# A change to a kernel

A Trainium2 kernel in Tile for eight cores. Each change is traced through the code before it is run; then its result is given, and at the end why.

## The inputs

From the reference program:

~~~python
D_MODEL = 1024
BATCH = 1
SEQ = 1024
DEPTH = 1
CTX_LEN = 256
GRID_W = 64
FOURIER_GROUPS = 4
FOURIER_GROUP_DIM = 128
FOURIER_WIDTH = FOURIER_GROUPS * FOURIER_GROUP_DIM
MLA_HEADS = 8
QK_NOPE_DIM = 64
QK_ROPE_DIM = 32
V_HEAD_DIM = 64
Q_LORA_RANK = 256
KV_LORA_RANK = 128
MIX_WIDTH = FOURIER_WIDTH + MLA_HEADS * V_HEAD_DIM
KV_COL = FOURIER_WIDTH + Q_LORA_RANK
IN_WIDTH = FOURIER_WIDTH + Q_LORA_RANK + KV_LORA_RANK + QK_ROPE_DIM
D_FF = -(-8 * D_MODEL // (3 * 256)) * 256
ROPE_BASE = 10000.0
NORM_EPS = 1e-6
Q_BLOCK = 128
kernel_name = "hybrid_fnet_mla_dit_block"
_drawn_inputs = setup_float32
def setup_float32(seed: int = 0) -> dict:
    key = jax.random.key(0)
    ks = jax.random.split(key, 20)
    f32 = jnp.float32
    def w(k, shape, fan_in):
        return jax.random.normal(k, shape, f32) * fan_in ** -0.5
    def gain(k, shape):
        return 1.0 + 0.1 * jax.random.normal(k, shape, f32)
    return {
        "x": jax.random.normal(ks[0], (BATCH, SEQ, D_MODEL), f32),
        "c": jax.random.normal(ks[1], (BATCH, D_MODEL), f32),
        "ctx": jax.random.normal(ks[2], (BATCH, CTX_LEN, D_MODEL), f32),
        "c_ctx": jax.random.normal(ks[3], (D_MODEL,), f32),
        "w_ada": w(ks[4], (DEPTH, D_MODEL, 6 * D_MODEL), D_MODEL),
        "b_ada": 0.02 * jax.random.normal(ks[5], (DEPTH, 6 * D_MODEL), f32),
        "g_pre_mix": gain(ks[6], (DEPTH, D_MODEL)),
        "g_post_mix": gain(ks[7], (DEPTH, D_MODEL)),
        "g_pre_ffn": gain(ks[8], (DEPTH, D_MODEL)),
        "g_post_ffn": gain(ks[9], (DEPTH, D_MODEL)),
        "w_in": w(ks[10], (DEPTH, D_MODEL, IN_WIDTH), D_MODEL),
        "g_q_a": gain(ks[11], (DEPTH, Q_LORA_RANK)),
        "w_q_b": w(ks[12], (DEPTH, Q_LORA_RANK, MLA_HEADS * (QK_NOPE_DIM + QK_ROPE_DIM)), Q_LORA_RANK),
        "g_kv_a": gain(ks[13], (DEPTH, KV_LORA_RANK)),
        "w_kv_b": w(ks[14], (DEPTH, KV_LORA_RANK, MLA_HEADS * (QK_NOPE_DIM + V_HEAD_DIM)), KV_LORA_RANK),
        "w_fourier": w(ks[15], (DEPTH, FOURIER_GROUPS, FOURIER_GROUP_DIM, FOURIER_GROUP_DIM), FOURIER_GROUP_DIM),
        "w_out": w(ks[16], (DEPTH, MIX_WIDTH, D_MODEL), MIX_WIDTH),
        "w_gate": w(ks[17], (DEPTH, D_MODEL, D_FF), D_MODEL),
        "w_up": w(ks[18], (DEPTH, D_MODEL, D_FF), D_MODEL),
        "w_down": w(ks[19], (DEPTH, D_FF, D_MODEL), D_FF),
    }
def setup_float32(seed=0):
    import zlib
    import numpy as np
    out = dict(_drawn_inputs(seed))
    spreads = {}
    factors = {'ctx': 4.186, 'g_q_a': 8.0}
    for name, (base, spread) in spreads.items():
        noise = np.random.default_rng([zlib.crc32(name.encode()), seed]).standard_normal(out[name].shape)
        drawn = base * np.exp(spread * noise) if base else spread * noise
        out[name] = __import__('jax').numpy.asarray(drawn.astype(out[name].dtype))
    for name, factor in factors.items():
        out[name] = (out[name] * factor).astype(out[name].dtype)
    return out
def setup_inputs():
    return {k: jnp.asarray(v).astype(jnp.bfloat16) for k, v in setup_float32(0).items()}
~~~

## The kernel

This version passes the check below.

~~~python
import math
from contextlib import ExitStack
import numpy as np
import ml_dtypes
import concourse.bass as bass
from concourse import mybir
from concourse.libnrt import PhysicalAddress, get_dma_mask_from_physical, logical_to_physical_core_id
BF = mybir.dt.bfloat16
F32 = mybir.dt.float32
ACT = mybir.ActivationFunctionType
ALU = mybir.AluOpType
AX = mybir.AxisListType
ALL = ("core_a", "core_b", "hbm")
RG = [list(range(8))]
EPS = 1e-6
T, D, F = 1024, 1024, 2816
KT = 8
NF = F // 256
def input_shard_spec():
    return {
        "x": (None, ALL, None),
        "c": (None, ALL),
        "c_ctx": (ALL,),
        "w_ada": (None, ALL, None),
        "ctx": (None, ALL, None),
        "w_kv_b": (None, None, ALL),
        "w_gate": (None, None, "hbm"),
        "w_up": (None, None, "hbm"),
        "w_down": (None, "hbm", None),
    }
def _tables():
    bf = ml_dtypes.bfloat16
    t = np.arange(T)
    ang = 2 * np.pi * ((t[:, None] * t[None, :]) % T) / T
    cs = np.cos(ang) / math.sqrt(T)
    sn = np.sin(ang) / math.sqrt(T)
    dft = np.zeros((8, 128, 4, 2, 2, 64), np.float32)
    for r in range(8):
        for k in range(4):
            for par in range(2):
                tau = slice(r * 128 + par, (r + 1) * 128, 2)
                dft[r, :, k, par, 0] = cs[k * 128:(k + 1) * 128, tau]
                dft[r, :, k, par, 1] = sn[k * 128:(k + 1) * 128, tau]
    c = np.arange(128)
    ac = 2 * np.pi * ((c[:, None] * c[None, :]) % 128) / 128
    cdft = np.concatenate([np.cos(ac), -np.sin(ac)], axis=1) / math.sqrt(128)
    half = 8
    inv = 10000.0 ** (-np.arange(half, dtype=np.float64) / half)
    row, col = t // 64, t % 64
    ar, acol = row[:, None] * inv[None], col[:, None] * inv[None]
    cos32 = np.concatenate([np.cos(ar), np.cos(ar), np.cos(acol), np.cos(acol)], 1)
    sin32 = np.concatenate([-np.sin(ar), np.sin(ar), -np.sin(acol), np.sin(acol)], 1)
    rope = np.concatenate([cos32, sin32], 1).reshape(8, 128, 64).astype(np.float32)
    ident = np.eye(128, dtype=np.float32)
    idd = np.zeros((128, 32), np.float32)
    idd[np.arange(64), np.arange(64) % 32] = 1.0
    consts = np.concatenate([ident, -ident, cdft, idd], axis=1)
    return (dft.reshape(8, 128, 1024).astype(bf), consts.astype(bf), rope)
def _phys(arm, r):
    return logical_to_physical_core_id(arm.logical - arm.logical % 8 + r, arm.node_id_4, trn_type="TRN2")
def _route(arm, r):
    ph = _phys(arm, r)
    pa = PhysicalAddress.from_phys(ph)
    return dict(pid=pa.pnc, routing_id=pa.rid, dma_engine_mask=get_dma_mask_from_physical(arm.pa.phys, ph))
def _engines(arm, src, dst):
    return bin(get_dma_mask_from_physical(_phys(arm, src), _phys(arm, dst))).count("1")
def kernel(tc, ins, outs):
    nc = tc.nc
    out = outs[0]
    V, S, G, P, SY = nc.vector, nc.scalar, nc.gpsimd, nc.tensor, nc.sync
    ET = mybir.EngineType
    dft_np, const_np, rope_np = _tables()
    dft_d = nc.inline_tensor(dft_np, name="dft_tab")
    const_d = nc.inline_tensor(const_np, name="const_tab")
    rope_d = nc.inline_tensor(rope_np, name="rope_tab")
    stack = ExitStack()
    sp = stack.enter_context(tc.sbuf_pool(name="sb", bufs=1))
    ps = stack.enter_context(tc.psum_pool(name="ps", bufs=1))
    def sb(shape, dt, name, **k):
        return sp.tile(shape, dt, name=name, **k)
    def psB(name, dt=F32):
        return ps.tile([128, 512 if dt == F32 else 1024], dt, name=name, tag="B", bufs=8)
    def flat(ap):
        return ap.rearrange("p a b -> p (a b)")
    cin = sb([128, 2], BF, "cin")
    rowsB = sb([59, 128], BF, "rowsB")
    rowsC = sb([24, 128], BF, "rowsC")
    consts = sb([128, 544], BF, "consts")
    ident, nident, cdft, idd = consts[:, 0:128], consts[:, 128:256], consts[:, 256:512], consts[0:64, 512:544]
    x_sb = sb([128, D], BF, "x_sb")
    ctx_sb = sb([64, D], BF, "ctx_sb")
    a1 = sb([128, 2048], BF, "a1", tag="tmp")
    a2 = sb([128, 4096], BF, "a2", tag="w8a")
    w_qkv = [sb([128, 4, 416], BF, f"w_qkv{i}") for i in range(2)]
    w_u = sb([128, KT, 512], BF, "w_u", tag="w8b")
    wq = sb([128, 2, 768], BF, "wq")
    wkv = sb([128, 128], BF, "wkv")
    rope = sb([128, 64], F32, "rope")
    dft = sb([128, 4, 256], BF, "dft")
    wf = sb([128, 4, 128], BF, "wf")
    wout = [sb([128, 4, D], BF, f"wout{i}") for i in range(2)]
    GCH = [(0, 4), (4, 4), (8, 3)]
    gate = [sb([128, KT, n * 128], BF, f"gate{f}") for f, n in GCH]
    up = [sb([128, KT, n * 128], BF, f"up{f}") for f, n in GCH]
    DCH = [(0, 4), (4, 4), (8, 3)]
    modall = sb([128, 9, 32], F32, "modall")
    kvT = sb([128, 8, 160], BF, "kvT")
    K = sb([128, 1280], BF, "K")
    Q = sb([128, T], BF, "Q")
    U = sb([128, 8, 512], BF, "U")
    m8 = sb([128, 9, 32], F32, "m8")
    attn = sb([128, 8, 64], BF, "attn")
    h2P = sb([128, KT, 128], BF, "h2P")
    yrecv = sb([128, D], BF, "yrecv")
    o_all = sb([128, 7, D], BF, "o_all")
    st = sb([128, 32], F32, "st")
    cols = sb([128, 83], F32, "cols")
    Vt = sb([128, 10, 65], BF, "Vt")
    mhalf = sb([128, 1], F32, "mhalf")
    phalf = sb([128, 1], F32, "phalf")
    wz = sb([128, 512], BF, "wz")
    ones = sb([128, 1], BF, "ones")
    V.memset(wz[:], 0.0)
    V.memset(st[:], 1.0)
    G.memset(mhalf[:], -0.5)
    G.memset(phalf[:], 0.5)
    G.memset(ones[:], 1.0)
    G.memset(Vt[:, :, 64:65], 1.0)
    G.memset(K[96:128, :], 0.0)
    G.memset(K[96:97, :], 1.0)
    G.memset(Q[96:128, :], 0.0)
    stack.enter_context(tc.manual_schedule(engines=None))
    w_ada, b_ada = ins["w_ada"], ins["b_ada"]
    wi = ins["w_in"][0].rearrange("(k p) c -> p k c", p=128)
    def rows(eng, dst, r0, n, src):
        eng.dma_start(out=dst[r0:r0 + n, :], in_=src.rearrange("(k p) -> k p", p=128))
    th = sb([128, 2], F32, "th")
    SY.dma_start(out=cin[:, 0:1], in_=ins["c"][0].rearrange("(p o) -> p o", o=1))
    S.dma_start(out=cin[:, 1:2], in_=ins["c_ctx"].rearrange("(p o) -> p o", o=1))
    SY.dma_start(out=a1[:], in_=w_ada[0, :, 0:2048])
    S.dma_start(out=x_sb[:], in_=ins["x"][0])
    S.activation(th[:], st[:, 30:32], ACT.Exp)
    rows(SY, rowsB, 0, 48, b_ada[0])
    rows(SY, rowsB, 48, 8, ins["g_pre_mix"][0])
    rows(SY, rowsB, 56, 1, ins["g_kv_a"][0])
    rows(SY, rowsB, 57, 2, ins["g_q_a"][0])
    for h in range(2):
        SY.dma_start(out=ctx_sb[32 * h:32 * h + 32, :], in_=ins["ctx"][0])
    SY.dma_start(out=consts[:], in_=const_d[:, :])
    SY.dma_start(out=w_qkv[0][:, 0:2, :], in_=wi[:, 0:2, 512:928])
    cc_stack = ExitStack()
    cc = cc_stack.enter_context(tc.collective(
        replica_groups=RG,
        shared_outs=[modall[:, 0:8, :], kvT[:], K[64:96, :], Q[0:96, :], U[:], m8[:, 0:8, :], attn[:], h2P[:], yrecv[:], o_all[:]],
        sems=14))
    (s_mod, s_kv, s_q, s_u, s_m8, s_at, s_h2, s_y, *s_o) = cc.sems
    def warm(n):
        pw = psB("pw")
        for _ in range(n):
            P.matmul(pw[:], lhsT=wz[:, 0:128], rhs=wz[:], start=True, stop=True)
    xh = sb([128, D], BF, "xh", tag="xh")
    ch = sb([64, D], BF, "ch")
    warm(8)
    S.activation(th[:], cin[:], ACT.Exp, scale=-1.0)
    V.tensor_scalar(th[:], th[:], 1.0, None, ALU.add)
    hc = sb([128, 2], F32, "hc")
    V.reciprocal(hc[:], th[:])
    sil = sb([128, 2], BF, "sil")
    V.tensor_tensor(sil[:], hc[:], cin[:], ALU.mult)
    pm1 = psB("pm1")
    for j in range(16):
        P.matmul(pm1[:, j * 2:j * 2 + 2], lhsT=a1[:, j * 128:(j + 1) * 128], rhs=sil[:], start=True, stop=True)
    mod1 = sb([128, 32], F32, "mod1")
    V.tensor_copy(mod1[:], pm1[:, 0:32])
    S.copy(w_qkv[0][0:1, 2, 0:1], mod1[0:1, 0:1])
    i_mod = cc.remote_dma_broadcast_einops(modall[:, 0:8, :], mod1[:], remote_sem=s_mod, repeat="R p c -> S p R c")
    warm(4)
    prB = psB("prB", BF)
    P.transpose(prB[:, 0:59], rowsB[:], ident[0:59, 0:59])
    warm(4)
    V.tensor_tensor_reduce(out=xh[:, 0:512], in0=x_sb[:, 0:512], in1=x_sb[:, 0:512], scale=1.0 / D, scalar=EPS, op0=ALU.mult,
                           op1=ALU.add, accum_out=st[:, 0:1])
    S.activation(xh[:, 512:1024], x_sb[:, 512:1024], ACT.Square, scale=D ** -0.5, accum_out=st[:, 10:11])
    G.tensor_scalar(st[:, 0:1], st[:, 0:1], st[:, 10:11], None, ALU.add)
    G.tensor_tensor(st[:, 1:2], st[:, 0:1], mhalf[:], ALU.pow)
    V.tensor_copy(cols[:, 0:59], prB[:, 0:59])
    g_pre, g_kv, g_q = cols[:, 48:56], cols[:, 56:57], cols[:, 57:59]
    V.tensor_copy(modall[:, 8, :].rearrange("p (j c) -> p j c", c=2), cols[:, 0:16].unsqueeze(2).to_broadcast([128, 16, 2]))
    V.tensor_tensor_reduce(out=ch[:, 0:256], in0=ctx_sb[:, 0:256], in1=ctx_sb[:, 0:256], scale=1.0 / D, scalar=EPS, op0=ALU.mult,
                           op1=ALU.add, accum_out=st[0:64, 2:3])
    SY.dma_start(out=w_qkv[0][:, 2:4, :], in_=wi[:, 2:4, 512:928])
    for h in range(2):
        SY.dma_start(out=w_qkv[1][:, 2 * h:2 * h + 2, :], in_=wi[:, 4 + 2 * h:6 + 2 * h, 512:928])
    pid = SY.partition_id()
    SY.dma_start(out=rope[:], in_=rope_d[bass.ds(pid, 1), :, :].rearrange("o p c -> p (o c)"))
    SY.dma_start(out=wq[:], in_=ins["w_q_b"][0].rearrange("(k p) c -> p k c", p=128))
    SY.dma_start(out=wkv[:], in_=ins["w_kv_b"][0])
    for h in range(2):
        SY.dma_start(out=w_u[:, 4 * h:4 * h + 4, :], in_=wi[:, 4 * h:4 * h + 4, 0:512])
    SY.dma_start(out=a2[:, 0:1024], in_=w_ada[0, :, 2048:3072])
    rows(SY, rowsC, 0, 8, ins["g_pre_ffn"][0])
    rows(SY, rowsC, 8, 8, ins["g_post_mix"][0])
    rows(SY, rowsC, 16, 8, ins["g_post_ffn"][0])
    S.activation(ch[:, 256:1024], ctx_sb[:, 256:1024], ACT.Square, scale=D ** -0.5, accum_out=st[0:64, 11:12])
    G.tensor_scalar(st[0:64, 3:4], st[0:64, 2:3], st[0:64, 11:12], None, ALU.add)
    G.tensor_tensor(st[0:64, 3:4], st[0:64, 3:4], mhalf[0:64, :], ALU.pow)
    V.tensor_scalar(xh[:, 0:512], x_sb[:, 0:512], st[:, 1:2], None, ALU.mult)
    S.activation(xh[:, 512:1024], x_sb[:, 512:1024], ACT.Copy, scale=st[:, 1:2])
    xT = sb([128, KT, 128], BF, "xT", tag="xT")
    cT = sb([128, KT, 32], BF, "cT")
    pxt = [psB("pxt", BF) for _ in range(2)]
    for k in range(8):
        P.transpose(pxt[k // 4][:, (k % 4) * 128:(k % 4 + 1) * 128], xh[:, k * 128:(k + 1) * 128], ident)
    S.copy(flat(xT[:, 0:4, :]), pxt[0][:, 0:512])
    warm(1)
    cc.wait_inc(s_mod, i_mod, acquire=[modall[:, 0:8, :]])
    mods = sb([128, 16, 2], F32, "mods")
    V.tensor_reduce(flat(mods[:]), modall[:].rearrange("p r c -> p c r"), AX.X, ALU.add)
    Ac = sb([128, 8, 2], F32, "Ac")
    V.scalar_tensor_tensor(Ac[:], mods[:, 8:16, :], 1.0, g_pre.unsqueeze(2).to_broadcast([128, 8, 2]), ALU.add, ALU.mult)
    V.tensor_copy(flat(xT[:, 4:8, :]), pxt[1][:, 0:512])
    dc = sb([64, 32], BF, "dc")
    dcf = sb([64, 32], F32, "dcf")
    G.tensor_scalar(dcf[:], idd, st[0:64, 3:4], None, ALU.mult)
    G.tensor_copy(dc[:], dcf[:])
    G.tensor_tensor(dc[32:64, :], dcf[32:64, :], dc[32:64, :], ALU.subtract)
    hT = sb([128, KT, 128], BF, "hT", tag="hT")
    hcT = sb([128, KT, 32], BF, "hcT")
    hcf = sb([128, KT, 32], F32, "hcf")
    HORD = (3, 0, 4, 1, 5, 6, 2, 7)
    for k in HORD:
        if k < 3:
            S.activation(hT[:, k, :], xT[:, k, :], ACT.Identity, bias=mods[:, k, 0:1], scale=Ac[:, k, 0:1])
        else:
            V.tensor_scalar(hT[:, k, :], xT[:, k, :], Ac[:, k, 0:1], mods[:, k, 0:1], ALU.mult, ALU.add)
    pct, pkv, pkc, pqa = psB("pct"), psB("pkv"), psB("pkc"), [psB("pqa") for _ in range(2)]
    for n, k in enumerate(HORD):
        if n == 2:
            for k2 in range(KT):
                P.matmul(pct[:, k2 * 32:(k2 + 1) * 32], lhsT=ctx_sb[:, k2 * 128:(k2 + 1) * 128], rhs=dc[:], start=True, stop=True)
        w = w_qkv[k // 4][:, k % 4, :]
        P.matmul(pkv[:, 0:160], lhsT=hT[:, k, :], rhs=w[:, 256:416], start=(n == 0), stop=(n == 7))
        for c in range(2):
            P.matmul(pqa[c][:, 0:128], lhsT=w[:, c * 128:(c + 1) * 128], rhs=hT[:, k, :], start=(n == 0), stop=(n == 7))
    S.copy(flat(cT[:]), pct[:, 0:256])
    KS = [slice(4 * h, 4 * h + 4) for h in range(2)]
    for ks in KS:
        V.tensor_tensor(hcf[:, ks, :], cT[:, ks, :], Ac[:, ks, 1:2].to_broadcast([128, 4, 32]), ALU.mult)
    for ks in KS:
        V.tensor_tensor(hcT[:, ks, :], hcf[:, ks, :], mods[:, ks, 1:2].to_broadcast([128, 4, 32]), ALU.add)
    for k in range(8):
        P.matmul(pkc[0:32, 0:160], lhsT=hcT[:, k, :], rhs=w_qkv[k // 4][:, k % 4, 256:416], start=(k == 0), stop=(k == KT - 1))
    kvn = sb([128, 160], BF, "kvn")
    kvc = sb([32, 160], BF, "kvc")
    qaT = sb([128, 2, 128], BF, "qaT")
    sqq = sb([128, 2, 128], BF, "sqq")
    jq = sb([128, 512], F32, "jq", tag="jq")
    S.activation(jq[:, 0:128], pkv[:, 0:128], ACT.Square, scale=128 ** -0.5, accum_out=st[:, 4:5])
    V.tensor_scalar(qaT[:, 0, :], pqa[0][:, 0:128], g_q[:, 0:1], None, ALU.mult)
    V.tensor_scalar(qaT[:, 1, :], pqa[1][:, 0:128], g_q[:, 1:2], None, ALU.mult)
    S.activation(sqq[:, 0, :], pqa[0][:, 0:128], ACT.Square)
    S.activation(sqq[:, 1, :], pqa[1][:, 0:128], ACT.Square)
    S.activation(jq[0:32, 128:256], pkc[0:32, 0:128], ACT.Square, scale=128 ** -0.5, accum_out=st[0:32, 5:6])
    S.copy(kvc[:, 128:160], pkc[0:32, 128:160])
    G.tensor_scalar(st[:, 6:7], st[:, 4:5], EPS, None, ALU.add)
    G.tensor_tensor(st[:, 6:7], st[:, 6:7], mhalf[:], ALU.pow)
    cosb, sinb = rope[:, 0:32], rope[:, 32:64]
    t1 = sb([128, 32], F32, "t1")
    t2 = sb([128, 2, 2, 8], F32, "t2")
    kr4 = pkv[:, 128:160].rearrange("p (a h e) -> p a h e", a=2, h=2)
    sn4 = sinb.rearrange("p (a h e) -> p a h e", a=2, h=2)
    V.tensor_tensor(t1[:], pkv[:, 128:160], cosb, ALU.mult)
    V.tensor_tensor(t2[:, :, 0, :], kr4[:, :, 1, :], sn4[:, :, 0, :], ALU.mult)
    V.tensor_tensor(t2[:, :, 1, :], kr4[:, :, 0, :], sn4[:, :, 1, :], ALU.mult)
    V.tensor_tensor(kvn[:, 128:160], t1[:], t2[:].rearrange("p a h e -> p (a h e)"), ALU.add)
    S.activation(kvn[:, 0:128], pkv[:, 0:128], ACT.Copy, scale=st[:, 6:7])
    mine_kv = sb([128, 160], BF, "mine_kv")
    mine_kr = sb([96, 160], BF, "mine_kr")
    wq3 = wq[:].rearrange("p k (h c) -> p k h c", c=96)
    pqr, pss, pt, ptr, pqn = psB("pqr"), psB("pss"), psB("pt", BF), psB("ptr", BF), psB("pqn")
    for k in range(2):
        P.matmul(pqr[:, 0:256], lhsT=qaT[:, k, :], rhs=wq3[:, k, :, 64:96], start=(k == 0), stop=(k == 1))
    for c in range(2):
        P.matmul(pss[:, 0:1], lhsT=sqq[:, c, :], rhs=ones[:], start=(c == 0), stop=(c == 1))
    P.transpose(ptr[64:96, 0:128], kvn[:, 128:160], ident)
    P.transpose(ptr[64:96, 128:160], kvc[:, 128:160], ident[0:32, 0:32])
    S.copy(mine_kr[64:96, :], ptr[64:96, 0:160])
    V.tensor_scalar(st[0:32, 7:8], st[0:32, 5:6], EPS, None, ALU.add)
    G.tensor_tensor(st[0:32, 7:8], st[0:32, 7:8], mhalf[0:32, :], ALU.pow)
    S.activation(kvc[:, 0:128], pkc[0:32, 0:128], ACT.Copy, scale=st[0:32, 7:8])
    for k in range(2):
        P.matmul(pqn[:], lhsT=qaT[:, k, :], rhs=wq3[:, k, :, 0:64], start=(k == 0), stop=(k == 1))
    P.transpose(pt[:, 0:128], kvn[:, 0:128], ident)
    P.transpose(pt[:, 128:160], kvc[:, 0:128], ident[0:32, 0:32])
    qs = sb([128, 8, 96], BF, "qs")
    qt1 = sb([128, 8, 32], F32, "qt1")
    qt2 = sb([128, 8, 2, 2, 8], F32, "qt2")
    qs1 = sb([128, 8, 32], F32, "qs1")
    rq = st[:, 9:10]
    pr3 = pqr[:, 0:256].rearrange("p (h c) -> p h c", c=32)
    V.tensor_scalar(st[:, 8:9], pss[:, 0:1], 1.0 / 256, EPS, ALU.mult, ALU.add)
    G.tensor_tensor(st[:, 9:10], st[:, 8:9], mhalf[:], ALU.pow)
    V.tensor_tensor(qt1[:], pr3, rope[:, 0:32].unsqueeze(1).to_broadcast([128, 8, 32]), ALU.mult)
    sn5 = rope[:, 32:64].rearrange("p (a b e) -> p a b e", a=2, b=2)
    q5 = pr3.rearrange("p h (a b e) -> p h a b e", a=2, b=2)
    for b in range(2):
        V.tensor_tensor(qt2[:, :, :, b, :], q5[:, :, :, 1 - b, :],
                        sn5[:, :, b, :].unsqueeze(1).to_broadcast([128, 8, 2, 8]), ALU.mult)
    V.tensor_tensor(qs1[:], qt1[:], qt2[:].rearrange("p h a b e -> p h (a b e)"), ALU.add)
    V.tensor_scalar(mine_kv[:], pt[:, 0:160], g_kv, None, ALU.mult)
    V.tensor_scalar(qs[:, :, 64:96], qs1[:], rq, None, ALU.mult)
    S.activation(qs[:, :, 0:64], pqn[:].rearrange("p (h c) -> p h c", c=64), ACT.Copy, scale=rq)
    i_kv = cc.remote_dma_broadcast_einops(K[64:96, :].rearrange("p (r c) -> p r c", r=8), mine_kr[64:96, :],
                                          remote_sem=s_kv, repeat="R p c -> S p R c")
    i_kv += cc.remote_dma_broadcast_einops(kvT[:], mine_kv[:], remote_sem=s_kv, repeat="R p c -> S p R c")
    pu = psB("pu")
    def u_mm(ks):
        for k in ks:
            P.matmul(pu[:], lhsT=hT[:, k, :], rhs=w_u[:, k, :], start=(k == 0), stop=(k == KT - 1))
    u_mm(range(3))
    mine_q = sb([96, 8, 128], BF, "mine_q")
    for h0, nh, eng in ((0, 3, V.tensor_copy), (3, 3, S.copy), (6, 2, V.tensor_copy)):
        pqt = psB("pqt", BF)
        for h in range(nh):
            P.transpose(pqt[0:96, h * 128:(h + 1) * 128], qs[:, h0 + h, :], ident)
        eng(flat(mine_q[:, h0:h0 + nh, :]), pqt[0:96, 0:nh * 128])
    u_mm(range(3, 8))
    i_q = cc.remote_dma_broadcast_einops(Q[0:96, :].rearrange("p (r c) -> p r c", r=8), mine_q[:],
                                         remote_sem=s_q, rearrange="R p S c -> S p R c")
    wo = ins["w_out"][0].rearrange("(k p) c -> p k c", p=128)
    wg = ins["w_gate"][0].rearrange("(k p) c -> p k c", p=128)
    wu = ins["w_up"][0].rearrange("(k p) c -> p k c", p=128)
    wd = ins["w_down"][0].rearrange("(k p) c -> p k c", p=128)
    def load_gu(i):
        f, n = GCH[i]
        SY.dma_start(out=gate[i][:], in_=wg[:, :, f * 128:(f + n) * 128])
        SY.dma_start(out=up[i][:], in_=wu[:, :, f * 128:(f + n) * 128])
    G.tensor_copy(wf[0:1, 0, 0:1], mine_q[0:1, 7, 0:1])
    G.tensor_copy(m8[:, 8, :], cols[:, 16:48])
    G.tensor_scalar(m8[:, 8, 16:24], m8[:, 8, 16:24], 1.0, None, ALU.add)
    SY.dma_start(out=wf[:], in_=ins["w_fourier"][0].rearrange("g c d -> c g d"))
    SY.dma_start(out=a2[:, 1024:4096], in_=w_ada[0, :, 3072:6144])
    mine_u = sb([128, 512], BF, "mine_u")
    S.copy(mine_u[:], pu[:])
    i_u = cc.remote_dma_broadcast_einops(U[:], mine_u[:], remote_sem=s_u, repeat="R p c -> S p R c")
    S.copy(dft[0:1, 0, 0:1], mine_u[0:1, 0:1])
    SY.dma_start(out=dft[:], in_=dft_d[bass.ds(pid, 1), :, :].rearrange("o p (k c) -> p (o k) c", c=256))
    SY.dma_start(out=wout[0][:], in_=wo[:, 0:4, :])
    cc.wait_inc(s_kv, i_kv, acquire=[kvT[:], K[64:96, :]])
    kflat = flat(kvT[:])
    pka, pkb, pkc2 = psB("pka"), psB("pkb"), psB("pkc2")
    for pk_, o, n in ((pka, 0, 512), (pkb, 512, 512), (pkc2, 1024, 256)):
        P.matmul(pk_[0:64, 0:n], lhsT=wkv[:, 0:64], rhs=kflat[:, o:o + n], start=True, stop=True)
    V.tensor_copy(K[0:64, 0:64], pka[0:64, 0:64])
    V.tensor_copy(K[0:64, 64:512], pka[0:64, 64:512])
    S.copy(K[0:64, 512:1024], pkb[0:64, :])
    S.copy(K[0:64, 1024:1280], pkc2[0:64, 0:256])
    mdft = sb([128, 4, 256], BF, "mdft")
    fA = sb([128, 4, 256], BF, "fA")
    mixT = sb([128, KT, 128], BF, "mixT")
    f_evac = []
    def f_weights(g2):
        pmc = psB("pmc")[:, 0:512]
        for gg in range(2):
            for q in range(2):
                P.matmul(pmc[:, gg * 256 + q * 128:gg * 256 + (q + 1) * 128], lhsT=cdft[:, q * 128:(q + 1) * 128],
                         rhs=wf[:, g2 * 2 + gg, :], start=True, stop=True)
        f_evac.append((mdft[:, g2 * 2:g2 * 2 + 2, :], pmc))
    pfs = {}
    fs = sb([128, 2, 4, 512], BF, "fs", tag="w8b")
    def f_fold(par, r):
        V.tensor_tensor(fs[:, par, r, :], U[:, r, :], U[:, r + 4, :], (ALU.add, ALU.subtract)[par])
    def f_copy(g):
        V.tensor_copy(fA[:, g, :].rearrange("p (q i par) -> p par q i", q=2, par=2),
                      pfs[g][:, 0:256].rearrange("p (par q i) -> p par q i", q=2, par=2))
    def f_time(g):
        pfs[g] = psB("pf")
        for par in range(2):
            for r in range(4):
                P.matmul(pfs[g][:, par * 128:(par + 1) * 128], lhsT=fs[:, par, r, g * 128:(g + 1) * 128],
                         rhs=dft[:, r, par * 128:(par + 1) * 128], start=(r == 0), stop=(r == 3))
    def f_chan(h):
        pf2 = psB("pf2")
        for g in range(2 * h, 2 * h + 2):
            for q in range(2):
                P.matmul(pf2[:, (g % 2) * 128:(g % 2 + 1) * 128], lhsT=mdft[:, g, q * 128:(q + 1) * 128],
                         rhs=fA[:, g, q * 128:(q + 1) * 128], start=(q == 0), stop=(q == 1))
        (S.copy, V.tensor_copy)[h](flat(mixT[:, 2 * h:2 * h + 2, :]), pf2[:, 0:256])
    cc.wait_inc(s_q, i_q, acquire=[Q[0:96, :]])
    sc = (64 + 32) ** -0.5
    mxb = sb([128, 8], BF, "mxb")
    rec = sb([128, 8], F32, "rec")
    mine_at = sb([128, 8, 64], BF, "mine_at")
    SHIFT, SAFE, NQ = 72.0, 146.0, T
    ksq = sb([96, 1280], BF, "ksq")
    qsq = sb([96, T], BF, "qsq")
    G.tensor_tensor(ksq[:], K[0:96, :], K[0:96, :], ALU.mult)
    G.tensor_tensor(qsq[:], Q[0:96, :], Q[0:96, :], ALU.mult)
    def sub_max(g):
        psub = psB("psub")
        for i in range(4):
            P.matmul(psub[:, i * 64:(i + 1) * 64], lhsT=Q[:, (4 * g + i) * 128:(4 * g + i + 1) * 128], rhs=K[:, 0:64],
                     start=True, stop=True)
        V.tensor_reduce(mxb[:, 4 * g:4 * g + 4], psub[:, 0:256].rearrange("p (t c) -> p t c", t=4), AX.X, ALU.max)
    def sub_row(g):
        for h in range(2):
            pmr = psB("pmr")
            for i in range(2):
                t = 4 * g + 2 * h + i
                P.matmul(pmr[96:128, i * 128:(i + 1) * 128], lhsT=mxb[:, t:t + 1].to_broadcast([128, 32]), rhs=nident,
                         start=True, stop=True, tile_position=(0, 96))
            o = g * 512 + h * 256
            if h or g:
                V.tensor_scalar(Q[96:128, o:o + 256], pmr[96:128, 0:256], -SHIFT / sc, None, ALU.add)
            else:
                S.activation(Q[96:128, o:o + 256], pmr[96:128, 0:256], ACT.Copy, bias=-SHIFT / sc)
    Gm = sb([128, D], BF, "Gm")
    Gf = sb([128, D], BF, "Gf")
    HS = [slice(n * 512, (n + 1) * 512) for n in range(2)]
    def g_mm(i, n):
        pg = psB("pg")
        for b in range(4):
            j = i * 4 + n * 4 + b
            P.matmul(pg[:, b * 128:(b + 1) * 128], lhsT=gcol[:, j:j + 1].to_broadcast([128, 128]), rhs=ident, start=True, stop=True)
        return pg
    fpos, fpes = {}, {}
    def fast_st(g, j):
        pst = psB("pst")
        P.matmul(pst[:], lhsT=K[:, j * 128:(j + 1) * 128], rhs=Q[:, g * 512:(g + 1) * 512], start=True, stop=True)
        pe = sb([128, 512], BF, "pexp", bufs=6)
        S.activation(pe[:], pst[:], ACT.Exp, scale=sc)
        fpes[(g, j)] = pe
    def fast_pv(g, j):
        if j == 0:
            fpos[g] = psB("po")
        for i in range(4):
            P.matmul(fpos[g][:, i * 65:(i + 1) * 65], lhsT=fpes[(g, j)][:, i * 128:(i + 1) * 128], rhs=Vt[:, j, :],
                     start=(j == 0 and i == 0), stop=(j == 9), skip_group_check=True)
    def fast_finish(g):
        po3 = fpos[g][:, 0:260].rearrange("p (h c) -> p h c", c=65)
        V.reciprocal(rec[:, 4 * g:4 * g + 4], po3[:, :, 64])
        V.tensor_tensor(mine_at[:, 4 * g:4 * g + 4, :], po3[:, :, 0:64],
                        rec[:, 4 * g:4 * g + 4].unsqueeze(2).to_broadcast([128, 4, 64]), ALU.mult)
    def fast(g, seq):
        for it in seq.split():
            (fast_st if it[0] == "J" else fast_pv)(g, int(it[1]))
    sub_max(0)
    sub_max(1)
    pv = [psB("pv0"), psB("pv1")]
    for j in range(10):
        P.matmul(pv[j // 8][:, (j % 8) * 64:(j % 8 + 1) * 64], lhsT=kflat[:, j * 128:(j + 1) * 128], rhs=wkv[:, 64:128],
                 start=(j % 8 == 0), stop=True, skip_group_check=True)
    S.copy(Vt[:, 0:8, 0:64], pv[0][:].rearrange("p (j c) -> p j c", c=64))
    S.copy(Vt[:, 8:10, 0:64], pv[1][:, 0:128].rearrange("p (j c) -> p j c", c=64))
    pm2 = psB("pm2")
    for j in range(8):
        P.matmul(pm2[:, j:j + 1], lhsT=a2[:, j * 128:(j + 1) * 128], rhs=sil[:, 0:1], start=True, stop=True)
    mod2 = sb([128, 32], F32, "mod2")
    sub_row(0)
    sub_row(1)
    V.tensor_copy(mod2[:, 0:8], pm2[:, 0:8])
    fast(0, "J0 J1")
    f_weights(0)
    f_weights(1)
    for dst, src in f_evac:
        V.tensor_copy(flat(dst), src[:])
    fast(0, "J2 J3 P0 J4 P1 J5 P2 J6 P3")
    fast(0, "J7 P4 J8 P5")
    prC = psB("prC", BF)
    P.transpose(prC[:, 0:24], rowsC[:], ident[0:24, 0:24])
    V.tensor_copy(cols[:, 59:83], prC[:, 0:24])
    g_pf, g_pm, g_po = (cols[:, 59 + 8 * i:67 + 8 * i] for i in range(3))
    pn = psB("pn")
    for j in range(10):
        P.matmul(pn[:, j:j + 1], lhsT=ksq[:, j * 128:(j + 1) * 128], rhs=ones[0:96, :], start=True, stop=True)
    for t in range(8):
        P.matmul(pn[:, 16 + t:17 + t], lhsT=qsq[:, t * 128:(t + 1) * 128], rhs=ones[0:96, :], start=True, stop=True)
    kx = sb([128, 1], BF, "kx")
    kmax = sb([128, 1], F32, "kmax")
    w1 = sb([128, 8], F32, "w1")
    w2 = sb([128, 8], F32, "w2")
    okb = sb([128, 2, 8], F32, "okb")
    cnt = sb([128, 1], F32, "cnt")
    cntb = sb([128, 1], BF, "cntb")
    flag = sb([1, 1], mybir.dt.int32, "flag")
    V.tensor_reduce(kmax[:], pn[:, 0:10], AX.X, ALU.max)
    V.tensor_scalar(kx[:], kmax[:], 1.02, None, ALU.mult)
    V.tensor_scalar(w1[:], mxb[:], SAFE / sc, None, ALU.add)
    V.tensor_tensor(w2[:], w1[:], w1[:], ALU.mult)
    V.tensor_scalar(okb[:, 0, :], w1[:], 0.0, None, ALU.is_ge)
    fast(0, "J9 P6")
    fast(1, "J0")
    fast(0, "P7")
    pk = psB("pk")
    P.matmul(pk[:, 0:128], lhsT=kx[:].to_broadcast([128, 128]), rhs=ident, start=True, stop=True)
    V.tensor_reduce(kmax[:], pk[:, 0:128], AX.X, ALU.max)
    V.tensor_scalar(w1[:], pn[:, 16:24], kmax[:], None, ALU.mult)
    V.tensor_tensor(okb[:, 1, :], w1[:], w2[:], ALU.is_le)
    V.tensor_tensor(w1[:], okb[:, 0, :], okb[:, 1, :], ALU.mult)
    V.tensor_reduce(cnt[:], w1[:], AX.X, ALU.add)
    V.tensor_copy(cntb[:], cnt[:])
    fast(1, "J1")
    fast(0, "P8")
    fast(1, "J2")
    fast(0, "P9")
    fast_finish(0)
    fast(1, "J3 P0")
    pm2b = psB("pm2b")
    for j in range(24):
        P.matmul(pm2b[:, j:j + 1], lhsT=a2[:, 1024 + j * 128:1152 + j * 128], rhs=sil[:, 0:1], start=True, stop=True)
    V.tensor_copy(mod2[:, 8:32], pm2b[:, 0:24])
    i_m8 = cc.remote_dma_broadcast_einops(m8[:, 0:8, :], mod2[:], remote_sem=s_m8, repeat="R p c -> S p R c")
    S.copy(wout[1][0:1, 0, 0:1], mod2[0:1, 0:1])
    SY.dma_start(out=wout[1][:], in_=wo[:, 4:8, :])
    pc = psB("pc")
    P.matmul(pc[0:1, 0:1], lhsT=cntb[:], rhs=ones[:], start=True, stop=True)
    V.tensor_copy(flag[:], pc[0:1, 0:1])
    cc.wait_inc(s_u, i_u, acquire=[U[:]])
    for i in range(6):
        f_fold(i % 2, i // 2)
    cc.wait_inc(s_m8, i_m8, acquire=[m8[:, 0:8, :]])
    mods2 = sb([128, 32], F32, "mods2")
    V.tensor_reduce(mods2[:], m8[:].rearrange("p r c -> p c r"), AX.X, ALU.add)
    gcol = sb([128, 16], BF, "gcol")
    G.tensor_tensor(gcol[:, 0:8], mods2[:, 0:8], g_pm, ALU.mult)
    G.tensor_tensor(gcol[:, 8:16], mods2[:, 24:32], g_po, ALU.mult)
    Bf = mods2[:, 8:16]
    Af = sb([128, 8], F32, "Af")
    G.tensor_tensor(Af[:], mods2[:, 16:24], g_pf, ALU.mult)
    for i in range(6, 8):
        f_fold(i % 2, i // 2)
    fast(1, "J4 P1 J5 P2 J6 P3")
    fast(1, "J7 P4")
    fast(1, "J8 P5 J9 P6 P7")
    pgm = [g_mm(0, 0)]
    fast(1, "P8")
    pgm.append(g_mm(0, 1))
    fast(1, "P9")
    fast_finish(1)
    for n in range(2):
        S.copy(Gm[:, HS[n]], pgm[n][:])
    okv = nc.values_load(flag[0:1, 0:1], min_val=0, max_val=1024)
    for g in range(4):
        f_time(g)
    with tc.If(okv < NQ):
        mxs = sb([128, 2, 3], F32, "mxs")
        fb = [psB("fb") for _ in range(4)]
        with tc.For_i(0, 4) as g:
            qg = bass.ds(g * 256, 256)
            for t in range(2):
                qq = Q[0:96, bass.ds(g * 256 + t * 128, 128)]
                for i, (o, n) in enumerate(((0, 512), (512, 512), (1024, 256))):
                    P.matmul(fb[i][:, 0:n], lhsT=qq, rhs=K[0:96, o:o + n], start=True, stop=True)
                    V.tensor_reduce(mxs[:, t, i:i + 1], fb[i][:, 0:n], AX.X, ALU.max)
            V.tensor_reduce(mxb[:, 0:2], mxs[:], AX.X, ALU.max)
            for t in range(2):
                P.matmul(fb[2][96:128, t * 128:(t + 1) * 128], lhsT=mxb[:, t:t + 1].to_broadcast([128, 32]), rhs=nident,
                         start=True, stop=True, tile_position=(0, 96))
            S.copy(Q[96:128, qg], fb[2][96:128, 0:256])
            for j in range(10):
                P.matmul(fb[j % 2][:, 0:256], lhsT=K[:, j * 128:(j + 1) * 128], rhs=Q[:, qg], start=True, stop=True)
                pe = sb([128, 512], BF, "pexp", bufs=6)
                S.activation(pe[:, 0:256], fb[j % 2][:, 0:256], ACT.Exp, scale=sc)
                for i in range(2):
                    P.matmul(fb[3][:, i * 65:(i + 1) * 65], lhsT=pe[:, i * 128:(i + 1) * 128], rhs=Vt[:, j, :],
                             start=(j == 0 and i == 0), stop=(j == 9), skip_group_check=True)
            po3 = fb[3][:, 0:130].rearrange("p (h c) -> p h c", c=65)
            V.reciprocal(rec[:, 0:2], po3[:, :, 64])
            V.tensor_tensor(mine_at[:, bass.ds(g * 2, 2), :], po3[:, :, 0:64],
                            rec[:, 0:2].unsqueeze(2).to_broadcast([128, 2, 64]), ALU.mult)
    i_at = cc.remote_dma_broadcast_einops(attn[:], mine_at[:], remote_sem=s_at, rearrange="R p S c -> S p R c")
    S.copy(gate[0][0:1, 0, 0:1], mine_at[0:1, 7, 0:1])
    for i in (0, 1):
        load_gu(i)
    for g in range(4):
        f_copy(g)
    f_chan(0)
    cc.wait_inc(s_at, i_at, acquire=[attn[:]])
    for h in range(2):
        pat = psB("pat", BF)
        for i in range(2):
            P.transpose(pat[:, i * 128:(i + 1) * 128], flat(attn[:, 4 * h + 2 * i:4 * h + 2 * i + 2, :]), ident)
        V.tensor_copy(flat(mixT[:, 4 + 2 * h:6 + 2 * h, :]), pat[:, 0:256])
    f_chan(1)
    x1 = sb([128, D], F32, "x1")
    ygb = sb([128, 2 * D], BF, "ygb", tag="tmp")
    xh2 = sb([128, D], BF, "xh2", tag="xh")
    jk = sb([128, 512], F32, "jk", tag="jq")
    jq2 = sb([128, 320], BF, "jq2")
    sm = sb([128, 20], F32, "sm")
    YS = [slice(a, b) for a, b in ((0, 320), (320, 640), (640, 896), (896, 1024))]
    ss, ca, sh, wc, qv, rm, fl = (sm[:, i:i + 1] for i in range(12, 19))
    def sc_(i):
        return sm[:, i:i + 1]
    for n in range(4):
        w = YS[n].stop - YS[n].start
        py = psB("py")[:, 0:w]
        for k in (4, 5, 6, 7, 0, 1, 2, 3):
            P.matmul(py, lhsT=mixT[:, k, :], rhs=wout[k // 4][:, k % 4, YS[n]], start=(k == 4), stop=(k == 3))
        def yg_sq(m):
            wm = YS[m].stop - YS[m].start
            S.activation(jq2[:, 0:wm], ygb[:, YS[m]], ACT.Square, scale=D ** -0.5, accum_out=sc_(4 + m))
        def yg_x(m):
            V.tensor_tensor_reduce(out=xh2[:, YS[m]], in0=ygb[:, YS[m]], in1=x_sb[:, YS[m]], scale=2.0 / D,
                                   scalar=sc_(7 + m) if m else 0.0, op0=ALU.mult, op1=ALU.add, accum_out=sc_(8 + m))
        def y_sq():
            S.activation(jk[:, 0:w], py, ACT.Square, scale=D ** -0.5, accum_out=sc_(n))
        if n > 1:
            y_sq()
        V.tensor_tensor(ygb[:, YS[n]], py, Gm[:, YS[n]], ALU.mult)
        if n < 2:
            y_sq()
            yg_x(n)
        if n == 0:
            yg_sq(0)
        if n == 1:
            G.tensor_scalar(ss, sc_(0), EPS, sc_(1), ALU.add, ALU.add)
        if n > 1:
            G.tensor_scalar(ss, sc_(n), ss, None, ALU.add)
    yg_x(2)
    V.tensor_scalar(wc, ss, st[:, 0:1], None, ALU.mult)
    V.tensor_scalar(fl, ss, EPS, None, ALU.mult)
    yg_x(3)
    for n in range(1, 4):
        yg_sq(n)
    G.tensor_tensor(sh, ss, phalf[:], ALU.pow)
    G.tensor_scalar(qv, sh, sc_(11), wc, ALU.mult, ALU.add)
    V.tensor_reduce(ca, sm[:, 4:8], AX.X, ALU.add)
    G.tensor_scalar(qv, qv, ca, fl, ALU.add, ALU.max)
    G.tensor_tensor(qv, qv, mhalf[:], ALU.pow)
    G.tensor_tensor(rm, ss, mhalf[:], ALU.pow)
    warm(4)
    pgf = [g_mm(2, 0), g_mm(2, 1)]
    warm(5)
    xy = sb([128, D], BF, "xy", tag="xh")
    for n in range(2):
        V.scalar_tensor_tensor(xy[:, HS[n]], x_sb[:, HS[n]], sh, ygb[:, HS[n]], ALU.mult, ALU.add)
    dy = sb([128, 128], BF, "dy")
    V.tensor_scalar(dy[:], ident, qv, None, ALU.mult)
    h2T = sb([128, KT, 128], BF, "h2T", tag="hT")
    KORD = (0, 2, 1, 3, 4, 5, 6, 7)
    for b in range(4):
        px2 = psB("px2")
        for n in range(2):
            k = 2 * b + n
            ck = slice(k * 128, (k + 1) * 128)
            P.matmul(px2[:, n * 128:(n + 1) * 128], lhsT=xy[:, ck], rhs=dy[:], start=True, stop=True)
        for n in range(2):
            k = 2 * b + n
            src = px2[:, n * 128:(n + 1) * 128]
            if k in (2, 3, 6):
                S.activation(h2T[:, k, :], src, ACT.Identity, bias=Bf[:, k:k + 1], scale=Af[:, k:k + 1])
            else:
                V.tensor_scalar(h2T[:, k, :], src, Af[:, k:k + 1], Bf[:, k:k + 1], ALU.mult, ALU.add)
    V.tensor_copy(Gf[:, HS[0]], pgf[0][:])
    S.copy(Gf[:, HS[1]], pgf[1][:])
    for n in range(2):
        V.scalar_tensor_tensor(x1[:, HS[n]], ygb[:, HS[n]], rm, x_sb[:, HS[n]], ALU.mult, ALU.add)
    for arm in tc.SwitchCoreId([ET.Pool], n=128):
        cc.remote_dma(h2P[:], h2T[:], remote_sem=s_h2, **_route(arm, (arm.logical % 8) ^ 1))
    cc.wait_inc(s_h2, 16, acquire=[h2P[:]])
    down = [sb([128, n, D], BF, f"down{f}", tag=tg) for (f, n), tg in zip(DCH, ("w8a", "w8b", "w6"))]
    S.copy(gate[2][0:1, 0, 0:1], h2T[0:1, 7, 0:1])
    load_gu(2)
    for i, (f, n) in enumerate(DCH):
        SY.dma_start(out=down[i][:], in_=wd[:, f:f + n, :])
    hm = sb([128, 2, NF, 128], BF, "hm")
    def gu(t, f0, n):
        src = (h2T, h2P)[t]
        pg_, pu_ = psB("pg_"), psB("pu_")
        for dst, w in ((pg_, gate), (pu_, up)):
            for i in range(n):
                f = f0 + i
                for k in KORD:
                    P.matmul(dst[:, i * 128:(i + 1) * 128], lhsT=w[f // 4][:, k, (f % 4) * 128:(f % 4 + 1) * 128],
                             rhs=src[:, k, :], start=(k == 0), stop=(k == 7))
        gu_out(t, f0, n, pg_, pu_)
    def gu_out(t, f0, n, pg_, pu_):
        sg = sb([128, 512], F32, "sg", bufs=2)
        S.activation(sg[:, 0:n * 128], pg_[:, 0:n * 128], ACT.Silu)
        V.tensor_tensor(flat(hm[:, t, f0:f0 + n, :]), sg[:, 0:n * 128], pu_[:, 0:n * 128], ALU.mult)
    pg0, pu0 = psB("pg0"), psB("pu0")
    for n, k in enumerate(KORD):
        for dst, w in ((pg0, gate), (pu0, up)):
            for i in range(4):
                P.matmul(dst[:, i * 128:(i + 1) * 128], lhsT=w[0][:, k, i * 128:(i + 1) * 128], rhs=h2T[:, k, :],
                         start=(n == 0 and i == 0), stop=(n == 7), skip_group_check=True)
    gu_out(0, 0, 4, pg0, pu0)
    gu(1, 0, 4)
    gu(1, 4, 4)
    gu(1, 8, 3)
    gu(0, 4, 4)
    def dn(t, py_, n):
        for f in range(NF):
            P.matmul(py_[:, 0:512], lhsT=hm[:, t, f, :], rhs=down[f // 4][:, f % 4, HS[n]],
                     start=(f == 0), stop=(f == NF - 1 and t == 1))
    ysend = sb([128, D], BF, "ysend", tag="xT")
    for n in range(2):
        pyp = psB("pyp")
        dn(1, pyp, n)
        (V.tensor_copy, S.copy)[n](ysend[:, HS[n]], pyp[:, 0:512])
    gu(0, 8, 3)
    for arm in tc.SwitchCoreId([ET.Pool], n=128):
        cc.remote_dma(yrecv[:], ysend[:], remote_sem=s_y, **_route(arm, (arm.logical % 8) ^ 1))
    cc.wait_inc(s_y, 16, acquire=[yrecv[:]])
    yg2 = sb([128, D], F32, "yg2", tag="tmp")
    rf = st[:, 26:27]
    py2 = [psB("py2") for _ in range(4)]
    def dn_own(n, w):
        for f in range(NF):
            P.matmul(py2[n][:, 0:w.stop - w.start], lhsT=hm[:, 0, f, :], rhs=down[f // 4][:, f % 4, w], start=(f == 0), stop=(f == NF - 1 and n < 2))
        if n == 2:
            P.matmul(py2[n][:, 0:w.stop - w.start], lhsT=ident, rhs=yrecv[:, w], start=False, stop=True)
    def f_sq(n, w):
        c = w.stop - w.start
        S.activation(jk[:, 0:c], py2[n][:, 0:c], ACT.Square, scale=D ** -0.5, accum_out=st[:, 24 + 2 * n:25 + 2 * n])
    def f_gain(n, w):
        V.tensor_tensor(yg2[:, w], py2[n][:, 0:w.stop - w.start], Gf[:, w], ALU.mult)
    FW = [slice(0, 512), slice(512, 832), slice(832, 1024)]
    z = sb([128, 512], F32, "z")
    for n in range(2):
        w = FW[n]
        c = w.stop - w.start
        dn_own(n, w)
        V.tensor_tensor(z[:, 0:c], py2[n][:, 0:c], yrecv[:, w], ALU.add)
        S.activation(jk[:, 0:c], z[:, 0:c], ACT.Square, scale=D ** -0.5, accum_out=st[:, 24 + 2 * n:25 + 2 * n])
        V.tensor_tensor(yg2[:, w], z[:, 0:c], Gf[:, w], ALU.mult)
    G.tensor_scalar(rf, st[:, 26:27], EPS, st[:, 24:25], ALU.add, ALU.add)
    dn_own(2, FW[2])
    f_sq(2, FW[2])
    f_gain(2, FW[2])
    G.tensor_scalar(rf, st[:, 28:29], rf, None, ALU.add)
    G.tensor_tensor(rf, rf, mhalf[:], ALU.pow)
    OW = [slice(0, 256), slice(256, 1024)]
    o_sb = [sb([128, w.stop - w.start], BF, f"o_sb{n}") for n, w in enumerate(OW)]
    groups = (((1, 2, 3), (4, 5, 6, 7)), ((1, 2, 4), (3, 5), (6,), (7,)))
    osems = (s_o[0:2], s_o[2:6])
    for n, w in enumerate(OW):
        V.scalar_tensor_tensor(o_sb[n][:], yg2[:, w], rf, x1[:, w], ALU.mult, ALU.add)
    o3 = out[0].rearrange("(r p) f -> p r f", p=128)
    for arm in tc.SwitchCoreId([ET.Pool, ET.SP], n=128):
        me = arm.logical % 8
        for n, hs in enumerate(OW):
            if me:
                (sem,) = [q for q, g in zip(osems[n], groups[n]) if me in g]
                cc.remote_dma(o_all[:, me - 1, hs], o_sb[n][:], remote_sem=sem, **_route(arm, 0))
            else:
                SY.dma_start(out=out[0, 0:128, hs], in_=o_sb[n][:])
        if me == 0:
            for n, hs in enumerate(OW):
                for sem, g in zip(osems[n], groups[n]):
                    cc.wait_inc(sem, sum(_engines(arm, r, 0) for r in g), acquire=[o_all[:, r - 1, hs] for r in g])
                    runs = []
                    for r in g:
                        if runs and runs[-1][1] == r:
                            runs[-1][1] = r + 1
                        else:
                            runs.append([r, r + 1])
                    for a, b in runs:
                        SY.dma_start(out=o3[:, a:b, hs], in_=o_all[:, a - 1:b - 1, hs])
    cc_stack.close()
    stack.close()
~~~

## The check

Each version is built for the chip and then run in the instruction-level simulator with its race detector on. The run must end, and the outputs must be finite and agree with the reference within bounds. A version can fail by a data race, a semaphore race, a deadlock, NaN or inf, wrong values, a read of memory that it has not written, or a refusal by the build. The simulator fills memory that was never written with NaN and refuses most reads of bytes that still belong to an earlier tile. Tile gives a tile its slot at its first write; tiles of one tag take their slots in the order in which the code first writes them, while other ready work may be reordered; a deadlock over slots is found when the kernel is built.

## Change 1, to the kernel above

~~~diff
--- before.py
+++ after.py
@@ -144,8 +144,8 @@
     rows(SY, rowsB, 48, 8, ins["g_pre_mix"][0])
     rows(SY, rowsB, 56, 1, ins["g_kv_a"][0])
     rows(SY, rowsB, 57, 2, ins["g_q_a"][0])
-    for h in range(2):
-        SY.dma_start(out=ctx_sb[32 * h:32 * h + 32, :], in_=ins["ctx"][0])
+    SY.dma_start(out=ctx_sb[0:32, :], in_=ins["ctx"][0])
+    G.dma_start(out=ctx_sb[32:64, :], in_=ins["ctx"][0])
     SY.dma_start(out=consts[:], in_=const_d[:, :])
     SY.dma_start(out=w_qkv[0][:, 0:2, :], in_=wi[:, 0:2, 512:928])
     cc_stack = ExitStack()
@@ -286,7 +286,8 @@
     P.transpose(ptr[64:96, 128:160], kvc[:, 128:160], ident[0:32, 0:32])
     S.copy(mine_kr[64:96, :], ptr[64:96, 0:160])
     V.tensor_scalar(st[0:32, 7:8], st[0:32, 5:6], EPS, None, ALU.add)
-    G.tensor_tensor(st[0:32, 7:8], st[0:32, 7:8], mhalf[0:32, :], ALU.pow)
+    V.tensor_scalar(st[:, 8:9], pss[:, 0:1], 1.0 / 256, EPS, ALU.mult, ALU.add)
+    G.tensor_tensor(st[:, 7:9], st[:, 7:9], mhalf[:].to_broadcast([128, 2]), ALU.pow)
     S.activation(kvc[:, 0:128], pkc[0:32, 0:128], ACT.Copy, scale=st[0:32, 7:8])
     for k in range(2):
         P.matmul(pqn[:], lhsT=qaT[:, k, :], rhs=wq3[:, k, :, 0:64], start=(k == 0), stop=(k == 1))
@@ -296,10 +297,8 @@
     qt1 = sb([128, 8, 32], F32, "qt1")
     qt2 = sb([128, 8, 2, 2, 8], F32, "qt2")
     qs1 = sb([128, 8, 32], F32, "qs1")
-    rq = st[:, 9:10]
+    rq = st[:, 8:9]
     pr3 = pqr[:, 0:256].rearrange("p (h c) -> p h c", c=32)
-    V.tensor_scalar(st[:, 8:9], pss[:, 0:1], 1.0 / 256, EPS, ALU.mult, ALU.add)
-    G.tensor_tensor(st[:, 9:10], st[:, 8:9], mhalf[:], ALU.pow)
     V.tensor_tensor(qt1[:], pr3, rope[:, 0:32].unsqueeze(1).to_broadcast([128, 8, 32]), ALU.mult)
     sn5 = rope[:, 32:64].rearrange("p (a b e) -> p a b e", a=2, b=2)
     q5 = pr3.rearrange("p h (a b e) -> p h a b e", a=2, b=2)
@@ -307,8 +306,8 @@
         V.tensor_tensor(qt2[:, :, :, b, :], q5[:, :, :, 1 - b, :],
                         sn5[:, :, b, :].unsqueeze(1).to_broadcast([128, 8, 2, 8]), ALU.mult)
     V.tensor_tensor(qs1[:], qt1[:], qt2[:].rearrange("p h a b e -> p h (a b e)"), ALU.add)
+    V.tensor_scalar(qs[:, :, 64:96], qs1[:], rq, None, ALU.mult)
     V.tensor_scalar(mine_kv[:], pt[:, 0:160], g_kv, None, ALU.mult)
-    V.tensor_scalar(qs[:, :, 64:96], qs1[:], rq, None, ALU.mult)
     S.activation(qs[:, :, 0:64], pqn[:].rearrange("p (h c) -> p h c", c=64), ACT.Copy, scale=rq)
     i_kv = cc.remote_dma_broadcast_einops(K[64:96, :].rearrange("p (r c) -> p r c", r=8), mine_kr[64:96, :],
                                           remote_sem=s_kv, repeat="R p c -> S p R c")
@@ -317,14 +316,14 @@
     def u_mm(ks):
         for k in ks:
             P.matmul(pu[:], lhsT=hT[:, k, :], rhs=w_u[:, k, :], start=(k == 0), stop=(k == KT - 1))
-    u_mm(range(3))
+    u_mm(range(2))
     mine_q = sb([96, 8, 128], BF, "mine_q")
     for h0, nh, eng in ((0, 3, V.tensor_copy), (3, 3, S.copy), (6, 2, V.tensor_copy)):
         pqt = psB("pqt", BF)
         for h in range(nh):
             P.transpose(pqt[0:96, h * 128:(h + 1) * 128], qs[:, h0 + h, :], ident)
         eng(flat(mine_q[:, h0:h0 + nh, :]), pqt[0:96, 0:nh * 128])
-    u_mm(range(3, 8))
+    u_mm(range(2, 8))
     i_q = cc.remote_dma_broadcast_einops(Q[0:96, :].rearrange("p (r c) -> p r c", r=8), mine_q[:],
                                          remote_sem=s_q, rearrange="R p S c -> S p R c")
     wo = ins["w_out"][0].rearrange("(k p) c -> p k c", p=128)
~~~

### Trace

1. The diff in order.
 - Hunk 1: the load loop for `ctx_sb` becomes two DMAs. Rows 0:32 are issued from `SY` and rows 32:64 from `G`. Buffer: `ctx_sb` [64, 1024] bf16.
 - Hunk 2: the pow on `st[0:32, 7:8]` becomes one pow over `st[:, 7:9]`, and the `pss` evacuation into `st[:, 8:9]` moves up in front of it. PSUM: `pss`.
 - Hunk 3: `rq` becomes `st[:, 8:9]`. The old evacuation and the pow into `st[:, 9:10]` go.
 - Hunk 4: the V writes of `qs[:, :, 64:96]` and `mine_kv` swap places.
 - Hunk 5: `u_mm` splits 2 + 6 where it was 3 + 5. PSUM: `pu`, beside the `pqt` tiles.

2. Hunk 1, bytes. The old loop with h = 0 and 1 wrote rows 0:32 and 32:64 from `ins["ctx"][0]`. Under `"ctx": (None, ALL, None)` each core's piece is 256 / 8 = 32 rows by 1024. The new lines write the same two ranges from the same source, so all 64 rows are still filled.

3. Hunk 1, engine. Is a DMA from `G` legal here? It is HBM to SBUF, bf16 to bf16, with no transpose. The Trainium skill (DMA: Bandwidth & Descriptors) says a DMA issued from GpSimd gets its descriptors from software and that this path serves plain direct copies; only the plain transpose is restricted to SP and ACT. Each descriptor run is a 2 KiB row, with 32 destination rows, so descriptor counts are small.

4. Hunk 1, order. Do the readers wait for both halves? The first reads are `V.tensor_tensor_reduce(out=ch[:, 0:256], in0=ctx_sb[:, 0:256], ...)` and `S.activation(ch[:, 256:1024], ctx_sb[:, 256:1024], ...)`, then the `pct` matmuls with `lhsT=ctx_sb[:, ...]`. All cover 64 partitions and so overlap both writes, and Tile derives a wait on each DMA from the tile access history. The two DMAs touch disjoint partitions, so they need no order between them. Nothing has touched `ctx_sb` before.

5. Neighbours on the Pool queue. In front of the new DMA stand the memsets of `mhalf`, `phalf`, `ones`, `Vt`, `K` and `Q`. Among what stands behind it is `G.tensor_scalar(st[:, 0:1], ...)`. The DMA waits for nothing computed, so it cannot close a cycle on that queue. Descriptor writing can be held up while VectorE holds the shared port pair, as the skill's SBUF page describes; that costs time only, because the holding instruction ends. The later remote DMAs name their own semaphores (`s_mod`, `s_kv`, ...), so the local DMA's completion adds nothing to those counts.

6. Hunk 2, operand contents. The new pow reads `st[:, 7:9]`, 128 partitions by 2. Who writes those bytes first?
 - Column 8, all partitions: `V.tensor_scalar(st[:, 8:9], pss[:, 0:1], 1.0 / 256, EPS, ...)`, printed one line earlier.
 - Column 7, partitions 0:32: `V.tensor_scalar(st[0:32, 7:8], st[0:32, 5:6], EPS, ...)`.
 - Column 7, partitions 32:128: only `V.memset(st[:], 1.0)`.
 
 The last group gives 1.0 to the power -0.5 = 1.0, so no unwritten byte and no NaN enters. Nobody reads those 96 values afterwards, since the reader is `scale=st[0:32, 7:8]`.

7. Hunk 2, shapes and legality. `mhalf[:].to_broadcast([128, 2])` takes a [128, 1] tile to [128, 2] with step 0, which matches in0 and out. All operands are fp32 SBUF, so GpSimd touches no PSUM; `pss` is still read by V. Output and in0 are the identical pattern, so each element is read before it is replaced by its own result. Each Q7 core works on its own 16 partitions, and no element crosses cores. Both inputs to pow are positive: mean square plus EPS.

8. Hunk 2, dependencies. Could merging the two chains deadlock? The pow now waits for `pss`, and kvc's `S.activation(kvc[:, 0:128], ...)` waits for the pow. On P, the `pss` matmuls stand before `ptr`, `pqn` and `pt`, and need `sqq`, whose two S activations stand before the kvc one. The chain S(sqq) → P(pss) → V → G → S(kvc) → P(pt second transpose) runs forward on every queue.

9. PSUM slots, tag "B", 8 buffers. First-write order around here is `pkv`, `pqa` twice, `pct`, `pkc`, `pqr`, `pss`, `ptr`, `pqn`, `pt`, `pu`, `pqt` three times. `ptr` is the eighth from `pkv`. `pqn` is the ninth and needs one free. `pct` is freed by `S.copy(flat(cT[:]), ...)` and the `pqa` pair by `qaT` and `sqq`, all before `pss` can be formed, so three are free for `pqn`, `pt` and `pu`. The first `pqt` is the twelfth. `pkv` is released by `S.activation(kvn[:, 0:128], ...)`, which the `pt` transpose already needs. No P write waits for a V or S instruction that itself waits for a later P write.

10. Hunk 3. Every use of `rq` is `V.tensor_scalar(qs[:, :, 64:96], qs1[:], rq, ...)` and `S.activation(qs[:, :, 0:64], ..., scale=rq)`. Would one of them catch column 8 before the pow, when it still holds the variance? Both are printed after the pow, and Tile's tracked write of `st[:, 7:9]` by G precedes them across engines. The value, (ss/256 + EPS)^-0.5, is what column 9 held. A search for other readers of `st[:, 9:10]` finds none; later columns in use are 24 and up, and 10 and 11 are accumulators written earlier.

11. Hunk 4. `qs[:, :, 64:96]` needs `qs1` and `rq`; `mine_kv` needs `pt` and `g_kv`. Neither reads the other's output. The transposes into `pqt` need both parts of `qs`, and the `i_kv` broadcast of `mine_kv` is printed after both. On V, `qs1` is still immediately before its reader, and Tile supplies the same-engine dependence.

12. Hunk 5. k = 0 has start, k = 1 follows; then 8 transposes go to `pqt` tiles, and k = 2 through 7 follow, with stop at 7. All eight k run once. Does a transpose clear `pu`'s written bits in between? The skill's PSUM page limits that clearing to the bank written, and live tiles hold separate banks, so `pu` keeps its partial sums. `S.copy(mine_u[:], pu[:])` is printed after the last one.

13. Weighing. No step leaves a fault. The riskiest new access is the widened read of `st[32:128, 7:8]`, closed by `V.memset(st[:], 1.0)`. Next is the Pool-issued load, closed by the overlap of its rows with every reader of `ctx_sb`. The outputs should equal those of the earlier version, and a pass is expected.

Verdict before the run: it passes the check (chance of passing: 88 in 100).

### Result

The version passed the check.

## Why change 1 passed

A near version read memory that it had not written, or went out of bounds:

~~~text
concourse.bass_interp.WorkerFailure: Worker process crashed during simulation: 1 (exit code 1), 2 (exit code 1), 3 (exit code 1), 4 (exit code 1), 5 (exit code 1), 6 (exit code 1), 7 (exit code 1), 8 (exit code 1)
Worker 1 raised ValueError: ctx_sb_105: access pattern [[32768, 2], [1, 32768]] at element offset 0, with 2-byte elements, spans bytes [0, 65536) of each partition, counted from the tensor's first byte there, but the tensor's bytes there are [0, 2048). On trn2 a run past the end does not wrap into the next partition: it lands on whatever is allocated after the tensor in the same one. Keep the access inside the tensor, or allocate one tensor that covers the whole range
[cut]
~~~

From that version to this one:

~~~diff
--- before.py
+++ after.py
@@ -145,5 +145,6 @@
     rows(SY, rowsB, 56, 1, ins["g_kv_a"][0])
     rows(SY, rowsB, 57, 2, ins["g_q_a"][0])
-    SY.dma_start(out=ctx_sb[:].rearrange("(a p) f -> a p f", a=2), in_=ins["ctx"][0].unsqueeze(0).to_broadcast([2, 32, D]))
+    SY.dma_start(out=ctx_sb[0:32, :], in_=ins["ctx"][0])
+    G.dma_start(out=ctx_sb[32:64, :], in_=ins["ctx"][0])
     SY.dma_start(out=consts[:], in_=const_d[:, :])
     SY.dma_start(out=w_qkv[0][:, 0:2, :], in_=wi[:, 0:2, 512:928])
~~~

The place most easily broken is the second copy of the context rows. `ctx_sb` is [64, 1024] bf16, 2048 bytes per partition, and rows 32:64 must lie in partitions 32 to 63. The passing version reaches them through dim 0 of its own destination: `G.dma_start(out=ctx_sb[32:64, :], in_=ins["ctx"][0])`, beside the SY load of rows 0:32.

The near version used one DMA with `ctx_sb[:].rearrange("(a p) f -> a p f", a=2)`. There dim 0 is `a`, with a step of 32 × 1024 = 32768 elements, and `p` has become a later dim. The message reads that as printed: `[[32768, 2], [1, 32768]]`, spanning bytes [0, 65536) of a partition whose tensor holds [0, 2048). Its rule, that a run past the end does not wrap into the next partition, agrees with the Trainium skill's SBUF and DMA pages: partitions come from dim 0 alone.

The other risk is the widened pow over `st[:, 7:9]`. Rows 32:128 of column 7 were filled by `V.memset(st[:], 1.0)`, column 8 by the moved `pss` evacuation, and `rq` now names column 8, which both `qs` writers read after the pow.

On a chip. No chip run of this version is shown, and a pass in the simulator leaves that open.

The trace in hindsight. The forecast was right. Steps 2 to 4 decided the load: 256 / 8 = 32 rows, the same two ranges, all 64 partitions covered before any reader. Step 6 decided the pow.

The counts of step 9 stand: slots go by first write, and `pct`, though created before `pkv`, is first written at n == 2, after `pkv` and the two `pqa`, so `ptr` is eighth and `pqn` ninth. Step 11 is false at "`qs1` is still immediately before its reader": in the earlier version the write of `mine_kv` stood between them, and hunk 4 is what makes them adjacent. Nothing rests on that word, because Tile supplies the dependence either way.

The pass settles the slot and wait-cycle doubts of steps 8 and 9.

To carry over. When an SBUF load is split or merged across partition blocks, check that each DMA's destination reaches its partitions through dim 0 alone. When an in-place op is widened over more columns or rows, find the earlier writer of every added byte.
